# Sliding-window layer: low halves of the odd weight pairs computed on the Pool engine instead of the Vector engine

A Trainium2 kernel in raw Bass, reviewed for correctness before it was run.

## The reference

~~~python
import math
import jax, jax.numpy as jnp
from jax import lax
import numpy as np
D_MODEL = 2048
BATCH = 1
SEQ = 256
DEPTH = 4
N_MIXERS = 3
ROPE_THETA = 10000.0
EPS = 1e-6
NEG = -1e30
DA_QK_DIM = 128
DA_V_DIM = 2 * DA_QK_DIM
DA_HEADS = D_MODEL // DA_V_DIM
DA_WIDTH = DA_HEADS * DA_V_DIM
DA_QBLOCK = 128
DA_IN = 2 * DA_HEADS * DA_QK_DIM * 2 + DA_WIDTH + DA_WIDTH
SW_HEAD_DIM = 64
SW_Q_HEADS = D_MODEL // SW_HEAD_DIM
SW_KV_HEADS = SW_Q_HEADS // 8
SW_GROUP = SW_Q_HEADS // SW_KV_HEADS
SW_WIDTH = SW_Q_HEADS * SW_HEAD_DIM
WINDOW = 128
SW_IN = SW_WIDTH + 2 * SW_KV_HEADS * SW_HEAD_DIM + SW_WIDTH
ML_HEADS = 8
ML_V_DIM = D_MODEL // ML_HEADS
ML_QK_DIM = ML_V_DIM // 2
ML_WIDTH = ML_HEADS * ML_V_DIM
ML_CHUNK = 64
ML_IN = 2 * ML_HEADS * ML_QK_DIM + ML_WIDTH + ML_WIDTH + 2 * ML_HEADS + ML_WIDTH
N_A = (DEPTH + 2) // 3
N_B = (DEPTH + 1) // 3
N_C = DEPTH // 3
kernel_name = "hybrid_diffattn_swa_sink_mlstm_gated"
def rmsnorm(x, g):
    xf = x.astype(jnp.float32)
    y = xf * lax.rsqrt(jnp.mean(xf * xf, axis=-1, keepdims=True) + EPS)
    return (y * g.astype(jnp.float32)).astype(x.dtype)
def rope_tables(positions, dim):
    inv_freq = ROPE_THETA ** (-jnp.arange(0, dim, 2, dtype=jnp.float32) / dim)
    ang = positions.astype(jnp.float32)[..., None] * inv_freq
    return jnp.cos(ang)[:, :, None, :], jnp.sin(ang)[:, :, None, :]
def rope(x, cos, sin):
    half = x.shape[-1] // 2
    x1, x2 = x[..., :half], x[..., half:]
    return jnp.concatenate([x1 * cos - x2 * sin, x2 * cos + x1 * sin], axis=-1).astype(x.dtype)
def diff_attention(h, w_in, w_out, lam, subln_g, cos, sin, lambda_init):
    B, S, _ = h.shape
    H, d, dv = DA_HEADS, DA_QK_DIM, DA_V_DIM
    nq = 2 * H * d
    proj = h @ w_in
    q, k, v, g = jnp.split(proj, [nq, 2 * nq, 2 * nq + DA_WIDTH], axis=-1)
    q = rope(q.reshape(B, S, 2 * H, d), cos, sin) * (d ** -0.5)
    k = rope(k.reshape(B, S, 2 * H, d), cos, sin)
    q = q.reshape(B, S, H, 2, d).transpose(0, 2, 3, 1, 4)
    k = k.reshape(B, S, H, 2, d).transpose(0, 2, 3, 1, 4)
    v = v.reshape(B, S, H, dv).transpose(0, 2, 1, 3)
    lamf = lam.astype(jnp.float32)
    lam_full = (jnp.exp(jnp.sum(lamf[0] * lamf[1])) - jnp.exp(jnp.sum(lamf[2] * lamf[3])) + lambda_init)
    nb = S // DA_QBLOCK
    qb = q.reshape(B, H, 2, nb, DA_QBLOCK, d).transpose(3, 0, 1, 2, 4, 5)
    kpos = jnp.arange(S)
    def attend(args):
        qblk, blk = args
        s = jnp.einsum('bhmqd,bhmkd->bhmqk', qblk, k, preferred_element_type=jnp.float32)
        qpos = blk * DA_QBLOCK + jnp.arange(DA_QBLOCK)
        mask = kpos[None, :] <= qpos[:, None]
        p = jax.nn.softmax(jnp.where(mask, s, NEG), axis=-1)
        pd = p[:, :, 0] - lam_full * p[:, :, 1]
        return jnp.einsum('bhqk,bhkv->bhqv', pd.astype(v.dtype), v, preferred_element_type=jnp.float32)
    o = lax.map(attend, (qb, jnp.arange(nb)))
    o = o.transpose(1, 0, 3, 2, 4).reshape(B, S, H, dv)
    o = rmsnorm(o, subln_g) * (1.0 - lambda_init)
    o = o.reshape(B, S, DA_WIDTH) * jax.nn.silu(g.astype(jnp.float32))
    return o.astype(h.dtype) @ w_out
def sliding_window_attention(h, w_in, w_out, sinks, cos, sin):
    B, S, _ = h.shape
    d, KV, G, W = SW_HEAD_DIM, SW_KV_HEADS, SW_GROUP, WINDOW
    nkv = KV * d
    proj = h @ w_in
    q, k, v, g = jnp.split(proj, [SW_WIDTH, SW_WIDTH + nkv, SW_WIDTH + 2 * nkv], axis=-1)
    q = rope(q.reshape(B, S, SW_Q_HEADS, d), cos, sin) * (d ** -0.5)
    k = rope(k.reshape(B, S, KV, d), cos, sin)
    v = v.reshape(B, S, KV, d)
    nb = S // W
    qb = q.reshape(B, nb, W, KV, G, d)
    kb = k.reshape(B, nb, W, KV, d)
    vb = v.reshape(B, nb, W, KV, d)
    pad = ((0, 0), (1, 0), (0, 0), (0, 0), (0, 0))
    kk = jnp.concatenate([jnp.pad(kb, pad)[:, :-1], kb], axis=2)
    vv = jnp.concatenate([jnp.pad(vb, pad)[:, :-1], vb], axis=2)
    s = jnp.einsum('bnqhgd,bnkhd->bhgnqk', qb, kk, preferred_element_type=jnp.float32)
    qrel = jnp.arange(W)[:, None] + W
    krel = jnp.arange(2 * W)[None, :]
    band = (krel <= qrel) & (qrel - krel < W)
    has_prev = (jnp.arange(nb)[:, None, None] > 0) | (krel[None] >= W)
    mask = band[None] & has_prev
    s = jnp.where(mask[None, None, None], s, NEG)
    sk = sinks.astype(jnp.float32).reshape(KV, G)[None, :, :, None, None, None]
    m = jnp.maximum(jnp.max(s, axis=-1, keepdims=True), sk)
    e = jnp.exp(s - m)
    p = e / (jnp.sum(e, axis=-1, keepdims=True) + jnp.exp(sk - m))
    o = jnp.einsum('bhgnqk,bnkhd->bnqhgd', p.astype(vv.dtype), vv, preferred_element_type=jnp.float32)
    o = o.reshape(B, S, SW_WIDTH) * jax.nn.silu(g.astype(jnp.float32))
    return o.astype(h.dtype) @ w_out
def mlstm(h, w_in, b_gates, w_out, norm_g):
    B, S, _ = h.shape
    H, dk, dv, L = ML_HEADS, ML_QK_DIM, ML_V_DIM, ML_CHUNK
    nqk = H * dk
    proj = h @ w_in
    q, k, v, o, gif, g = jnp.split(
        proj, [nqk, 2 * nqk, 2 * nqk + ML_WIDTH, 2 * nqk + 2 * ML_WIDTH, 2 * nqk + 2 * ML_WIDTH + 2 * H], axis=-1)
    nc = S // L
    def chunks(t, dim):
        return t.reshape(B, nc, L, H, dim).transpose(1, 0, 3, 2, 4)
    qc = chunks(q * (dk ** -0.5), dk)
    kc = chunks(k, dk)
    vc = chunks(v, dv)
    gates = (gif.astype(jnp.float32) + b_gates.astype(jnp.float32)).reshape(B, S, 2, H)
    i_pre = gates[:, :, 0].reshape(B, nc, L, H).transpose(1, 0, 3, 2)
    log_f = jax.nn.log_sigmoid(gates[:, :, 1]).reshape(B, nc, L, H).transpose(1, 0, 3, 2)
    causal = jnp.tril(jnp.ones((L, L), dtype=bool))
    def step(carry, xs):
        C, n, m = carry
        qx, kx, vx, ix, fx = xs
        b = jnp.cumsum(fx, axis=-1)
        logw = jnp.where(causal, b[..., :, None] - b[..., None, :] + ix[..., None, :], NEG)
        log_inter = b + m[..., None]
        m_t = jnp.maximum(log_inter, jnp.max(logw, axis=-1))
        w_intra = jnp.exp(logw - m_t[..., None])
        w_inter = jnp.exp(log_inter - m_t)
        a = jnp.einsum('bhtd,bhsd->bhts', qx, kx, preferred_element_type=jnp.float32) * w_intra
        num = (jnp.einsum('bhts,bhsv->bhtv', a, vx)
               + w_inter[..., None] * jnp.einsum('bhvd,bhtd->bhtv', C, qx))
        den = jnp.sum(a, axis=-1) + w_inter * jnp.einsum('bhd,bhtd->bht', n, qx)
        hx = num / jnp.maximum(jnp.abs(den), jnp.exp(-m_t))[..., None]
        m_new = m_t[..., -1]
        wk = jnp.exp(b[..., -1:] - b + ix - m_new[..., None])
        decay = jnp.exp(b[..., -1] + m - m_new)
        C_new = decay[..., None, None] * C + jnp.einsum('bhs,bhsv,bhsd->bhvd', wk, vx, kx)
        n_new = decay[..., None] * n + jnp.einsum('bhs,bhsd->bhd', wk, kx)
        return (C_new, n_new, m_new), hx
    init = (jnp.zeros((B, H, dv, dk), jnp.float32), jnp.zeros((B, H, dk), jnp.float32),
            jnp.zeros((B, H), jnp.float32))
    _, hs = lax.scan(step, init, (qc, kc, vc, i_pre, log_f))
    hs = hs.transpose(1, 0, 3, 2, 4).reshape(B, S, H, dv)
    hs = rmsnorm(hs, norm_g).reshape(B, S, ML_WIDTH)
    out = hs * jax.nn.sigmoid(o.astype(jnp.float32)) * jax.nn.silu(g.astype(jnp.float32))
    return out.astype(h.dtype) @ w_out
def setup_inputs(seed: int = 0) -> dict:
    key = jax.random.key(seed)
    ks = jax.random.split(key, 16)
    f32 = jnp.float32
    nrm = lambda k, shape, s: jax.random.normal(k, shape, f32) * s
    x = jax.random.normal(ks[0], (BATCH, SEQ, D_MODEL), f32)
    positions = jnp.broadcast_to(jnp.arange(SEQ, dtype=jnp.int32), (BATCH, SEQ))
    norm_g = 1.0 + nrm(ks[1], (DEPTH, D_MODEL), 0.02)
    final_g = 1.0 + nrm(ks[2], (D_MODEL,), 0.02)
    da_w_in = nrm(ks[3], (N_A, D_MODEL, DA_IN), D_MODEL ** -0.5)
    da_w_out = nrm(ks[4], (N_A, DA_WIDTH, D_MODEL), DA_WIDTH ** -0.5)
    da_lambda = nrm(ks[5], (N_A, 4, DA_QK_DIM), 0.1)
    da_subln_g = 1.0 + nrm(ks[6], (N_A, DA_V_DIM), 0.02)
    sw_w_in = nrm(ks[7], (N_B, D_MODEL, SW_IN), D_MODEL ** -0.5)
    sw_w_out = nrm(ks[8], (N_B, SW_WIDTH, D_MODEL), SW_WIDTH ** -0.5)
    sw_sinks = nrm(ks[9], (N_B, SW_Q_HEADS), 0.5)
    ml_w_in = nrm(ks[10], (N_C, D_MODEL, ML_IN), D_MODEL ** -0.5)
    ib = nrm(ks[11], (N_C, ML_HEADS), 0.1)
    fb = 3.0 + nrm(ks[12], (N_C, ML_HEADS), 0.5)
    ml_b_gates = jnp.concatenate([ib, fb], axis=-1)
    ml_w_out = nrm(ks[13], (N_C, ML_WIDTH, D_MODEL), ML_WIDTH ** -0.5)
    ml_norm_g = 1.0 + nrm(ks[14], (N_C, ML_V_DIM), 0.02)
    return {"x": x, "positions": positions, "norm_g": norm_g, "final_g": final_g,
            "da_w_in": da_w_in, "da_w_out": da_w_out, "da_lambda": da_lambda, "da_subln_g": da_subln_g,
            "sw_w_in": sw_w_in, "sw_w_out": sw_w_out, "sw_sinks": sw_sinks,
            "ml_w_in": ml_w_in, "ml_b_gates": ml_b_gates, "ml_w_out": ml_w_out, "ml_norm_g": ml_norm_g}
def reference(x, positions, norm_g, final_g, da_w_in, da_w_out, da_lambda, da_subln_g,
              sw_w_in, sw_w_out, sw_sinks, ml_w_in, ml_b_gates, ml_w_out, ml_norm_g):
    cos_a, sin_a = rope_tables(positions, DA_QK_DIM)
    cos_b, sin_b = rope_tables(positions, SW_HEAD_DIM)
    for i in range(DEPTH):
        hn = rmsnorm(x, norm_g[i])
        kind, j = i % N_MIXERS, i // N_MIXERS
        if kind == 0:
            lambda_init = 0.8 - 0.6 * math.exp(-0.3 * i)
            y = diff_attention(hn, da_w_in[j], da_w_out[j], da_lambda[j], da_subln_g[j],
                               cos_a, sin_a, lambda_init)
        elif kind == 1:
            y = sliding_window_attention(hn, sw_w_in[j], sw_w_out[j], sw_sinks[j], cos_b, sin_b)
        else:
            y = mlstm(hn, ml_w_in[j], ml_b_gates[j], ml_w_out[j], ml_norm_g[j])
        x = x + y.astype(x.dtype)
    return rmsnorm(x, final_g)
_drawn_inputs = setup_inputs
def setup_inputs(seed=0):
    import zlib
    import numpy as np
    out = dict(_drawn_inputs(seed))
    spreads = {}
    factors = {'final_g': 2.766, 'da_subln_g': 4.482, 'sw_sinks': 5.723, 'ml_norm_g': 8.0}
    for name, (base, spread) in spreads.items():
        noise = np.random.default_rng([zlib.crc32(name.encode()), seed]).standard_normal(out[name].shape)
        drawn = base * np.exp(spread * noise) if base else spread * noise
        out[name] = __import__('jax').numpy.asarray(drawn.astype(out[name].dtype))
    for name, factor in factors.items():
        out[name] = (out[name] * factor).astype(out[name].dtype)
    return out
~~~

## The kernel before

This version passed the check below.

Parts that the change does not touch are left out, as marked.

~~~python
import math
from contextlib import ExitStack
import numpy as np
import concourse.bass as bass
from concourse import mybir
P = 128
F32 = mybir.dt.float32
F32R = mybir.dt.float32r
I32 = mybir.dt.int32
ALU = mybir.AluOpType
ACT = mybir.ActivationFunctionType
AX_X = mybir.AxisListType.X
D = 2048
S = 256
T = S // P
KC = D // P
JW = 512
PAIRS = KC // 2
RING = 8
LAG = 4
ITERS = 4
EPS = 1e-6
NEG = -1e30
THETA = 10000.0
MAGIC = 12582912.0
LAYERS = [("da", 0), ("sw", 0), ("ml", 0), ("da", 1)]
NL = len(LAYERS)
HEAD_JOBS = {"da": 0, "sw": 1, "ml": 0}
ITER_JOBS = {"da": 4, "sw": 2, "ml": 4}
ITER_EMPTIED_BY = {"da": ["act", "act", "dve", "dve"], "sw": ["act", "dve"], "ml": ["act", "dve", "act", "dve"]}
OUT_JOBS = D // JW
BLK = 3 * P
# ... lines 33 to 35 left out
TWO = dict(order=out_order((0, 1), (2, 3)), end=(14, 16, 24, 32), sum=(18, 20, 27, 35), write=(22, 24, 31, 39),
           read=(24, 26, 33, 41), split=(24, 26, 33, 40), gain=(20, 22, 29), total=(37,))
THREE = dict(order=out_order((0, 1, 2), (3,)), end=(20, 22, 24, 32), sum=(24, 26, 28, 35), write=(29, 31, 33, 40),
             read=(31, 33, 35, 40), split=(30, 32, 34, 40), gain=(26, 28, 30), total=(37,))
OUT = {"da": THREE, "sw": dict(TWO, split=(24, 26, 33, 37), turn=(33,)), "ml": TWO}
MOVED = {"da": 4, "sw": 3, "ml": 4}
DA = dict(q_evac=11, q_turn=12, q_write=19, q_read=21, q_copy=20, k_evac=19, k_turn=20, k_write=27, k_read=29, k_copy=28,
          v_evac=27, score=25, softmax=29, diff=(31, 33), p_turn=34, p_write=39, p_read=41, p_copy=40, pv=(37, 38), ssq=(41, 42),
          g_tanh=35, gate=36, mix=45, o_write=50, o_read=52, o_split=54, o_split_last=51)
SW = dict(kv_evac=3, sink_set=10, v_stage=14, k_T=5, k_hi=9, k_lo=(10, 13), q_evac=11, q_T=11, q_hi=(15, 16), q_lo=(15, 15, 17, 18),
# ... lines 46 to 48 left out
ML = dict(qk_evac=11, q_turn=12, q_write=17, q_read=19, qk_copy=19, score=(17, 18), decay=(18, 19), weigh=(21, 22),
          v_evac=19, pv=(20, 21), den=25, ssq=26, comb=29, o_tanh=27,
          g_tanh=35, gate=36, mix=37, o_write=43, o_read=45, o_split=45)
COUNTS = {
# ... lines 53 to 106 left out
KINDS = ("start", "da", "sw", "ml")
# ... lines 108 to 118 left out
BASE = _bases()
# ... lines 120 to 129 left out
def _jobs():
    first, loop, out, by = [], [], [], []
    for kind, _ in LAYERS:
        first.append(len(by))
        by += ["act"] * HEAD_JOBS[kind]
        loop.append(len(by))
        by += ITER_EMPTIED_BY[kind] * ITERS
        out.append(len(by))
        by += ["dve"] * OUT_JOBS
    return first, loop, out, by
JOB0, LOOP0, OUT0, EMPTIED_BY = _jobs()
NJOBS = len(EMPTIED_BY)
J0_LAST = NJOBS - 1
def emptied(l, j, i=0):
    who = EMPTIED_BY[j]
    per = ITER_JOBS[LAYERS[l][0]]
    in_loop = LOOP0[l] <= j < OUT0[l]
    step = 2 * sum(w == who for w in EMPTIED_BY[LOOP0[l]:LOOP0[l] + per]) if in_loop else 0
    return who, i * step + 2 * sum(w == who for w in EMPTIED_BY[:j + 1])
class Own:
    def __init__(self, eng, sem):
        self.eng, self.sem, self.n, self.more = eng, sem, 0, 0
    def step(self, instruction):
        instruction.then_inc(self.sem, 1)
        self.n += 1
    def wait(self, but=0):
        self.eng.wait_ge(self.sem, self.more + self.n - but)
    def enter(self, i, per):
        self.at, self.per = self.n, per
        self.more = (i - 1) * per
    def leave(self):
        assert self.n - self.at == self.per, (self.n - self.at, self.per)
        self.n += (ITERS - 2) * self.per
        self.more = 0
OWN_STEPS = {
    ("dve", "da"): 27, ("dve", "sw"): 32, ("dve", "ml"): 13,
    ("pool", "da"): 4, ("pool", "sw"): 0, ("pool", "ml"): 2,
}
class Place:
    def __init__(self, l, phase, i, idx):
        self.l, self.kind, self.phase, self.i, self.idx = l, LAYERS[l][0], phase, i, idx
        self.period = PAIRS * ITER_JOBS[self.kind]
        self.first = isinstance(i, int)
        self.start = l == 0 and phase == "iter" and self.first
    def due(self, when):
        if self.phase == "iter" and when == self.idx:
            return self.i
        if self.phase == "iter" and when == self.idx + self.period and not self.first:
            return self.i - 1
        if self.phase == "out" and when == self.idx + self.period:
            return ITERS - 1
        return None
    def last_due(self, when):
        return ITERS - 1 if self.phase == "out" and when == self.idx + self.period else None
    def loop_due(self, when):
        return None if self.phase == "out" else self.due(when)
    def x_due(self, what):
        if self.phase == "out":
            l, at = self.l, self.idx
        elif self.phase == "iter" and not self.first or self.l == 0:
            return None
        else:
            l = self.l - 1
            at = PAIRS * OUT_JOBS + self.idx + (PAIRS * HEAD_JOBS[self.kind] if self.phase == "iter" else 0)
        places = OUT[LAYERS[l][0]].get(what, ())
        return (l, places.index(at)) if at in places else None
def walk(eng, l, pair, own=None, who=None):
    kind = LAYERS[l][0]
    nj = ITER_JOBS[kind]
    for p in range(PAIRS * HEAD_JOBS[kind]):
        pair(Place(l, "head", None, p), JOB0[l], 0, 0, p)
    for j in range(nj):
        for p in range(PAIRS):
            pair(Place(l, "iter", 0, j * PAIRS + p), LOOP0[l] + j, 0, j, p)
    with eng.Fori(1, ITERS) as i:
        if own:
            own.enter(i, OWN_STEPS[who, kind])
        for j in range(nj):
            for p in range(PAIRS):
                pair(Place(l, "iter", i, j * PAIRS + p), LOOP0[l] + j, i, j, p)
        if own:
            own.leave()
    for j in range(OUT_JOBS):
        for p in range(PAIRS):
            pair(Place(l, "out", None, j * PAIRS + p), OUT0[l] + j, 0, j, p)
def build(nc, x, positions, norm_g, final_g, da_w_in, da_w_out, da_lambda, da_subln_g, sw_w_in, sw_w_out,
          sw_sinks, ml_w_in, ml_b_gates, ml_w_out, ml_norm_g, freqs, out):
    ctx = ExitStack()
    with ctx:
        def sb(name, shape, dt=F32):
            return ctx.enter_context(nc.sbuf_tensor(name, shape, dt))
        def sem(name):
            return ctx.enter_context(nc.semaphore(name))
# ... lines 223 to 225 left out
        with ExitStack() as place:
            raw = place.enter_context(nc.sbuf_tensor("raw", [P, KC, JW], F32))
        w_lo = sb("w_lo", [P, KC, JW], F32R)
        w_hi = sb("w_hi", [P, RING, JW], F32R)
        qs, gs = (sb(n, [P, T, JW]) for n in ("qs", "gs"))
        shared = sb("shared", [P, D])
# ... lines 232 to 273 left out
        PAD = 64
        m_end = sb("m_end", [8, 1])
        exp_nm = sb("exp_nm", [P, T, 8])
        VW = S + 2
        with ExitStack() as place:
            q0 = place.enter_context(nc.sbuf_tensor("q0", [P, 4, P], F32))
            q1_hi, q1_lo = (place.enter_context(nc.sbuf_tensor(n, [P, 4, P], F32R)) for n in ("q1_hi", "q1_lo"))
            kT_hi, kT_lo = (place.enter_context(nc.sbuf_tensor(n, [P, 4, S], F32R)) for n in ("kT_hi", "kT_lo"))
        with ExitStack() as place:
            q_split = place.enter_context(nc.sbuf_tensor("q_split", [P, 8, S], F32R))
            k_all = place.enter_context(nc.sbuf_tensor("k_all", [P, 4, T, 2, P], F32R))
            o_rest = place.enter_context(nc.sbuf_tensor("o_rest", [64, 2, S], F32))
# ... lines 286 to 308 left out
        o_dram = nc.dram_tensor("o_turning", (P, T * JW), F32, kind="Internal").ap()
# ... lines 310 to 312 left out
        q_dram = nc.dram_tensor("q_turning", (P, T * JW), F32, kind="Internal").ap()
        q_rows = q_dram.rearrange("(j n) (t i r) -> n t j i r", j=4, t=T, i=4)
        k_dram = nc.dram_tensor("k_turning", (P, T * JW), F32, kind="Internal").ap()
# ... lines 316 to 320 left out
        def q_chunks(c, t=None, n=None):
            blocks = slice(0, 8) if t is None else slice(4 * t, 4 * t + 4)
            part = q_landed[:, blocks]
            return part[:, :, c, :] if n is None else part[:, :, c:c + n, :].rearrange("p a k r -> p k a r")
        def in_blocks(part):
            return part.rearrange("p k (a r) -> p k a r", r=32)
        x_dram = [nc.dram_tensor(f"x_turning{b}", (P, T * JW), F32, kind="Internal").ap() for b in range(3)]
# ... lines 328 to 331 left out
        p_dram = nc.dram_tensor("p_turning", (P, 2 * BLK), F32, kind="Internal").ap()
# ... lines 333 to 342 left out
        def x_on_pe(l, n):
            return l < 0 or l < NL - 1 and n >= MOVED[LAYERS[l][0]]
        def x_kept(l, n):
            return l == NL - 1 or x_on_pe(l, n)
        def x_tp(l, n):
            use = n if l < 0 else n - MOVED[LAYERS[l][0]]
            return [in_out(l, f"tp_{b}", use) for b in range(2)]
        RUN = T * (PAD + P)
        run_a, run_b = (vs_row[:, RUN * n:RUN * n + RUN].rearrange("p (t n) -> p t n", t=T) for n in range(2))
        F_r, m_r = (gs_row[:, S * n:S * n + S].rearrange("p (t n) -> p t n", t=T) for n in range(2))
        gate_rows = th[0:32, 0, 0:S]
        def bank(name):
            return ctx.enter_context(nc.psum_tensor(name, [P, 512], F32))
        acc = [[bank(f"acc{b}{t}") for t in range(T)] for b in range(2)]
        tp = [bank(f"tp{b}") for b in range(2)]
        sc = [bank(f"sc{b}") for b in range(2)]
        def ml_values(h, t):
            return (sc if t == 0 else tp)[h][:, 0:VW]
        raw_full = [sem(f"raw_full{s}") for s in range(PAIRS)]
        raw_half = [sem(f"raw_half{s}") for s in range(PAIRS)]
        hi_ready, lo_ready = sem("hi_ready"), sem("lo_ready")
        first_in, first_hi, first_lo = sem("first_in"), sem("first_hi"), sem("first_lo")
        pairs_done = sem("pairs_done")
        act_emptied, dve_emptied = sem("act_emptied"), sem("dve_emptied")
        full = {n: sem(n + "_full") for n in ("tp_0", "tp_1", "sc_0", "sc_1")}
        free = {n: sem(n + "_free") for n in ("tp_0", "tp_1", "sc_0", "sc_1")}
        sig = {n: sem(n) for n in COUNTS if n not in full}
        tiles_done = sem("tiles_done")
        x_summed, rstd_ready = sem("x_summed"), sem("rstd_ready")
        dve_own, act_started, pool_own = sem("dve_own"), sem("act_started"), sem("pool_own")
        scores_seen = sem("scores_seen")
        gate_dve, gate_act, picks_ready = sem("gate_dve"), sem("gate_act"), sem("picks_ready")
        x0_in = [sem(f"x0_in{c}") for c in range(2)]
        x_in = [None] + [sem(f"x_in{n}") for n in range(1, OUT_JOBS)]
        gains_in, small_in, wg_in, final_in = sem("gains_in"), sem("small_in"), sem("wg_in"), sem("final_in")
        consts, tables, angles = sem("consts"), sem("tables"), sem("angles")
        y_gained, y_ready, y_act, stored = sem("y_gained"), sem("y_ready"), sem("y_act"), sem("stored")
        SMALL = 16 * 6
        block = ctx.enter_context(nc.Block())
        def wait_emptied(eng, l, j, i=0):
            who, value = emptied(l, j, i)
            eng.wait_ge(act_emptied if who == "act" else dve_emptied, value)
        def scale_col(l, c2):
            kind, j = LAYERS[l]
            at = NL * KC + {"da": 2 * j, "ml": 4}.get(kind, 0) + c2
            return None if kind == "sw" else gcol[:, at:at + 1]
        @block.sync
        def _(sp):
            def load_x(n):
                cols = slice(JW * n, JW * n + JW)
                sp.dma_start(xres[:, :, cols], x[0, :, cols].rearrange("(t p) n -> p t n", p=P)).then_inc(x_in[n], 16)
            def load_first(w):
                for p in range(PAIRS):
                    if p in (2, 3, 5):
                        load_x((p + 1) // 2)
                    if p == LAG:
                        load_small()
                    s = p
                    rows_of = w[P * 2 * p:P * 2 * p + 2 * P, 0:JW].rearrange("(k p) n -> p k n", p=P)
                    if p == 0:
                        sp.dma_start(raw[:, 0, :], rows_of[:, 0]).then_inc(first_in, 16)
                        load_x0(1)
                        sp.dma_start(raw[:, 1, :], rows_of[:, 1]).then_inc(raw_full[0], 16)
                        continue
                    sp.dma_start(raw[:, 2 * s:2 * s + 2, :], rows_of).then_inc(raw_full[s], 16)
            def load_x0(c):
                cols = slice(S * c, S * c + S)
                sp.dma_start(xres[:, :, cols], x[0, :, cols].rearrange("(t p) n -> p t n", p=P)).then_inc(x0_in[c], 16)
            load_x0(0)
# ... lines 412 to 471 left out
            def load_out(w, l):
                for q, (n, p) in enumerate(OUT[LAYERS[l][0]]["order"]):
                    s = q % PAIRS
                    sp.wait_ge(pairs_done, PAIRS * (OUT0[l] - 1) + q + 1)
                    rows_of = w[P * 2 * p:P * 2 * p + 2 * P, :].rearrange("(k p) n -> p k n", p=P)
                    sp.dma_start(raw[:, 2 * s:2 * s + 2, :], rows_of[:, :, JW * n:JW * n + JW]).then_inc(raw_full[s], 16)
                    moves(Place(l, "out", None, q))
                    if l == NL - 1 and q == 2 * PAIRS:
# ... lines 480 to 496 left out
            for l, (kind, n) in enumerate(LAYERS):
                w_in = {"da": da_w_in, "sw": sw_w_in, "ml": ml_w_in}[kind][n]
                w_out = {"da": da_w_out, "sw": sw_w_out, "ml": ml_w_out}[kind][n]
                def iteration(i):
                    J = LOOP0[l] + ITER_JOBS[kind] * i
                    opening = l == 0 and isinstance(i, int)
                    also = [lambda p, j=j: moves(Place(l, "iter", i, PAIRS * j + p)) for j in range(ITER_JOBS[kind])]
                    if kind == "da":
                        for j in range(4):
                            if opening and j == 0:
                                load_first(w_in)
                            else:
                                load(w_in, D * j + JW * i, J + j, also=also[j])
                    elif kind == "sw":
                        load(w_in, JW * i, J, also=also[0])
                        load(w_in, D + JW + JW * i, J + 1, also=also[1])
                    else:
# ... lines 514 to 516 left out
                        load(w_in, 3 * D + 16 + JW * i, J + 3, also=also[3])
                if kind == "sw":
                    load(w_in, D, JOB0[l], also=lambda p: moves(Place(l, "head", None, p)))
                iteration(0)
                with sp.Fori(1, ITERS) as i:
                    iteration(i)
                load_out(w_out, l)
            for t in range(T):
                rows_t = slice(P * t, P * t + P)
                sp.wait_ge(y_ready, 3 * t + 1)
                sp.dma_start(out[0, rows_t, 0:JW], xres[:, t, 0:JW]).then_inc(stored, 16)
# ... lines 528 to 533 left out
        def _(pool):
            own = Own(pool, pool_own)
            def select(ap, compare, fill, base, step, channel):
                pool.affine_select(out=ap, in_=ap, compare_op=compare, fill=fill, base=base,
                                   pattern=[[step, P]], channel_multiplier=channel).then_inc(consts, 1)
            own.step(pool.memset(ident[:], 0.0))
            own.wait()
            select(ident[:], ALU.not_equal, 1.0, 0, -1, 1)
            for t in (masks, mask_ml, x_ss):
                own.step(pool.memset(t[:], 0.0))
            for t in (ones, tri):
                own.step(pool.memset(t[:], 1.0))
            own.step(pool.memset(half_pow[:], -0.5))
            own.step(pool.memset(eps_t[:], EPS))
            for width, t in inv_width.items():
                own.step(pool.memset(t[:], 1.0 / width))
            own.wait()
            for c in (1, 3):
                select(masks[:, P * c:P * c + P], ALU.is_ge, NEG, 0, -1, 1)
            select(masks[:, 2 * P:3 * P], ALU.is_gt, NEG, 0, 1, -1)
            select(mask_ml[:], ALU.is_ge, -NEG, 0, 1, -1)
            select(tri[:], ALU.is_ge, 0.0, 0, 1, -1)
            def inverse_root(to, ms, ss, width):
                n = ms.shape[1]
                own.step(pool.tensor_tensor(ms, ss, inv_width[width][:, 0:n], ALU.mult))
                own.wait()
                own.step(pool.tensor_tensor(ms, ms, eps_t[:, 0:n], ALU.add))
                own.wait()
                return pool.tensor_tensor(to, ms, half_pow[:, 0:n], ALU.pow)
            for l in range(NL):
                pool.wait_ge(x_summed, l + 1)
                inverse_root(rstd[:], x_ms[:], x_sum[:], D).then_inc(rstd_ready, 1)
                pool.wait_ge(rstd_ready, 2 * l + 1)
                pool.tensor_scalar(rstd_half[:], rstd[:], 0.5, 0.0, ALU.mult, ALU.add).then_inc(rstd_ready, 1)
                if l == 0:
                    wg_rows = ml_w_in[0, :, 3 * D:3 * D + 16].rearrange("(k p) n -> p k n", p=P)
                    pool.dma_start(wg_raw[:], wg_rows).then_inc(wg_in, 16)
                if LAYERS[l][0] == "sw":
                    continue
                kind = LAYERS[l][0]
                with pool.Fori(0, ITERS) as i:
                    own.more = i * OWN_STEPS["pool", kind]
                    if kind == "da":
                        for h in range(2):
                            pool.wait_ge(sig["ssq_done"], in_iter(l, "ssq_done", i, 2 * h + 2))
                            inverse_root(o_rs[:, h, :], o_ms[:, h, :], o_ss[:, h, :], S).then_inc(sig["o_rstd"], 1)
                    else:
                        flat = [a[:].rearrange("p a b -> p (a b)") for a in (o_rs, o_ms, o_ss)]
                        pool.wait_ge(sig["ssq_done"], in_iter(l, "ssq_done", i, 4))
                        inverse_root(*flat, S).then_inc(sig["o_rstd"], 1)
                own.more = 0
                own.n += (ITERS - 1) * OWN_STEPS["pool", kind]
            for t in range(T):
                pool.wait_ge(x_summed, NL + t + 1)
                pool.tensor_tensor(rstd[:, t:t + 1], x_ms[:, t:t + 1], half_pow[:, 0:1], ALU.pow).then_inc(rstd_ready, 1)
        @block.scalar
        def _(act):
            def tables_of_angles():
                act.wait_ge(angles, 1)
                for n, (a, b) in enumerate(((cos_a[:], cos_b[:]), (sin_a[:, :, 1, :], sin_b[:, :, 1, :]))):
# ... lines 594 to 841 left out
            def pair(w, j0, i, j, p):
                J = j0 + ITER_JOBS[w.kind] * i
# ... lines 844 to 852 left out
                if w.start and w.idx == 0:
                    act.wait_ge(first_in, 16)
                    act.activation(w_hi[:, 0, :], raw[:, 0, :], ACT.Copy).then_inc(first_hi, 1)
                act.wait_ge(raw_full[p], 16 * J + 16)
                if w.kind == "ml" and w.phase == "iter" and j == 0:
                    act.wait_ge(raw_half[p], i * 16 + 16)
                if not (j0 == 0 and w.first and p < LAG):
                    act.wait_ge(pairs_done, PAIRS * J + p + 1 - LAG)
                q = 2 * (p % LAG)
                if w.start and w.idx == 0:
                    act.activation(w_hi[:, 1, :], raw[:, 1, :], ACT.Copy).then_inc(hi_ready, 1)
                else:
                    act.activation(w_hi[:, q:q + 2, :], raw[:, 2 * p:2 * p + 2, :], ACT.Copy).then_inc(hi_ready, 1)
                if w.kind == "sw":
                    sides[w.kind](w, w.l)
# ... lines 868 to 880 left out
        def _(pe):
# ... lines 882 to 926 left out
            def side_da(w, l):
# ... lines 928 to 936 left out
                for h in range(2):
                    if (i := w.due(DA["pv"][h])) is not None:
                        pe.wait_ge(sig["p_lo"], in_iter(l, "p_lo", i, 1))
                        wait_emptied(pe, l, LOOP0[l] + 2, i)
                        mixed(h, in_iter(l, f"sc_{h}", i, 2))
            def side_sw(w, l):
# ... lines 943 to 1031 left out
            def side_ml(w, l):
                if w.phase == "iter" and w.first:
                    gates(w, l)
                for h in range(2):
# ... lines 1036 to 1041 left out
                    if (i := w.due(ML["pv"][h])) is not None:
                        wait_emptied(pe, l, LOOP0[l] + 1, i)
                        pe.wait_ge(free[f"sc_{h}"], in_iter(l, f"sc_{h}", i, 1))
                        pe.wait_ge(gate_dve, 7)
# ... lines 1046 to 1051 left out
                        last.then_inc(full[f"tp_{h}"], 1)
            sides = {"da": side_da, "sw": side_sw, "ml": side_ml}
            def inputs_ready(w, j, p):
                if w.start and j == 0:
                    pe.wait_ge(free[f"tp_{p % 2}"], in_out(-1, f"tp_{p % 2}", p // 2 + 1))
                    return
                for b in {0: (0, 1), 6: (0,), 7: (1,)}.get(p, ()):
                    name = f"tp_{b}"
                    if w.phase == "out" and j == 0 and w.kind == "sw":
                        pe.wait_ge(sig["ot_done"], in_iter(w.l, "ot_done", ITERS - 2 if p == 0 else ITERS - 1,
                                                           2 if p == 0 else b + 1))
                    elif w.phase == "out" and j == 0:
                        pe.wait_ge(sig["ot_lo"], in_iter(w.l, "ot_lo", ITERS - 2 if p == 0 else ITERS - 1,
                                                         2 if p == 0 else b + 1))
                if w.first_job_of_layer:
                    for b in {6: (0,), 7: (1,)}.get(p, ()) if x_on_pe(w.l - 1, OUT_JOBS - 1) else ():
                        pe.wait_ge(free[f"tp_{b}"], x_tp(w.l - 1, OUT_JOBS - 1)[b] + 1)
                    if p % 2 == 0 and not x_on_pe(w.l - 1, p // 2):
                        pe.wait_ge(sig["x_lo"], in_out(w.l - 1, "x_lo", p // 2 + 1))
            def pair(w, j0, i, j, p):
                J = j0 + ITER_JOBS[w.kind] * i
                w.first_job_of_layer = j0 == JOB0[w.l] and (w.phase == "head" or w.first)
                if w.start and w.idx == 0:
                    pe.wait_ge(first_lo, 1)
                else:
                    pe.wait_ge(lo_ready, PAIRS * J + p + 1)
                slot, whole = 2 * (p % LAG), 2 * p
                if w.phase == "out":
                    j, p = OUT[w.kind]["order"][w.idx]
                    j0 = OUT0[w.l] + j
                b = j0 % 2
                banks = out_bank(w.l, j) if w.phase == "out" else acc[b]
                if p == 0:
                    if banks is tp:
                        for t in range(T):
                            fill_wait(f"tp_{t}", in_out(w.l, f"tp_{t}", 0))
                    elif w.phase == "iter" and not w.first and j < 2:
                        wait_emptied(pe, w.l, j0 + ITER_JOBS[w.kind] - 2, i - 1)
                    elif j0 >= 2:
                        if w.phase == "iter" and not w.first:
                            wait_emptied(pe, w.l, j0 - 2, i)
                        else:
                            l2 = max(n for n in range(NL) if JOB0[n] <= j0 - 2)
                            wait_emptied(pe, l2, j0 - 2, 0)
                inputs_ready(w, j, p)
                hi, lo = (ot_hi, ot_lo) if w.phase == "out" else (xt_hi, xt_lo)
                def chunk(k, t):
                    c = slice(P * t, P * t + P)
                    at, at_lo = (slot + k - 2 * p) % RING, whole + k - 2 * p
                    stop = k == KC - 1 or (j0 == J0_LAST and t == 1 and k == KC - RING - 1)
                    return three(banks[t][:], hi[:, k, c], lo[:, k, c], w_hi[:, at, :], w_lo[:, at_lo, :], k == 0, stop)
                if J0_LAST == j0 and p >= PAIRS - LAG:
                    for k in (2 * p, 2 * p + 1):
                        m = chunk(k, 0)
                    if p == PAIRS - 1:
                        m.then_inc(tiles_done, 1)
                        wait_emptied(pe, NL - 1, J0_LAST - 1)
                        for n in range(2):
                            cols = slice(S * n, S * n + S)
                            for k in range(KC - RING, KC):
                                at, at_lo = (slot + k - 2 * p) % RING, whole + k - 2 * p
                                m = three(acc[1 - b][n][:, 0:S], hi[:, k, P:S], lo[:, k, P:S], w_hi[:, at, cols],
                                          w_lo[:, at_lo, cols], k == KC - RING, k == KC - 1)
                            m.then_inc(tiles_done, 1)
                    return
                for k in (2 * p, 2 * p + 1):
                    if w.start and w.idx == 0 and k == 1:
                        pe.wait_ge(lo_ready, 1)
                    for t in range(T):
                        m = chunk(k, t)
# ... lines 1122 to 1139 left out
        def _(dve):
# ... lines 1141 to 1144 left out
            TWO_PI = 2 * math.pi
# ... lines 1146 to 1148 left out
            LIM = 3.1415925
# ... lines 1150 to 1335 left out
            def mix(l, i, factors):
                wait_emptied(dve, l, LOOP0[l] + 3, i)
                for h in range(2):
                    for t in range(T):
# ... lines 1340 to 1356 left out
            def side_da(w, l):
                n_da = LAYERS[l][1]
                par = LOOP0[l] % 2
                for t in range(T):
                    if (i := w.due(DA["q_evac"] + t)) is not None:
                        wait_emptied(dve, l, LOOP0[l], i)
                        if t == 0 and not (isinstance(i, int) and i == 0):
                            dve.wait_ge(sig["k_written"], in_iter(l, "k_written", i, 0))
                        rope(qs, t, 4, 64, cos_a, sin_a, JW, in_iter(l, "roped", i, t))
                    if (i := w.due(DA["k_evac"] + t)) is not None:
                        wait_emptied(dve, l, LOOP0[l] + 1, i)
                        if t == 0:
                            dve.wait_ge(sig["q_written"], in_iter(l, "q_written", i, 64))
# ... lines 1370 to 1383 left out
                if (i := w.due(DA["k_copy"])) is not None:
                    dve.wait_ge(sig["k_moved"], in_iter(l, "k_moved", i, 16))
                    dve.wait_ge(sig["qk_hi"], in_iter(l, "qk_hi", i, 2))
                    dve.tensor_tensor(in_blocks(kT_lo[:]), k_landed.rearrange("p a k r -> p k a r"),
                                      in_blocks(kT_hi[:].bitcast(F32)), ALU.subtract).then_inc(sig["k_lo"], 1)
                for m in range(4):
                    if (i := w.due(DA["softmax"] + m)) is not None:
# ... lines 1391 to 1433 left out
            def side_sw(w, l):
                par = LOOP0[l] % 2
                for g in range(4):
                    if (i := w.due(SW["o_sum"][g])) is not None:
                        if g == 0:
                            wait_emptied(dve, l, LOOP0[l] + 1, i)
                        dve.wait_ge(full["sc_1"], in_iter(l, "sc_1", i, 1 + g))
                        dve.wait_ge(sig["o_rest"], in_iter(l, "o_rest", i, g + 1))
# ... lines 1442 to 1448 left out
                for t in range(T):
# ... lines 1450 to 1452 left out
                    if (i := w.due(SW["q_evac"] + t)) is not None:
                        wait_emptied(dve, l, LOOP0[l], i)
                        rope(qs, t, 8, 32, cos_b, sin_b, JW, in_iter(l, "roped", i, t))
                if (i := w.due(SW["sink_set"])) is not None:
                    dve.tensor_copy(sink_cur[:], sinks[:, bass.ds(8 * i, 8)]).then_inc(sig["sink_set"], 1)
                if (i := w.due(SW["v_stage"] + 1)) is not None:
                    dve.wait_ge(sig["v_hi"], in_iter(l, "v_hi", i, 1))
                    dve.tensor_tensor(v_both[:, :, 64:P], ks[:, :, bass.ds(64 * i + S, 64)], v_both[:, :, 0:64].bitcast(F32),
                                      ALU.subtract).then_inc(sig["v_staged"], 1)
                for a in range(2):
                    if w.phase == "iter" and w.first and w.idx == SW["k_lo"][a]:
# ... lines 1464 to 1490 left out
                for g in range(2):
                    if (i := w.due(SW["g_scale"][g])) is not None:
                        four = slice(4 * g, 4 * g + 4)
                        wait_emptied(dve, l, LOOP0[l] + 1, i)
                        own.wait()
                        for t in range(T):
# ... lines 1497 to 1513 left out
                for h in range(8):
# ... lines 1515 to 1518 left out
                    if (i := w.due(SW["p_copy"] + 1 + h)) is not None:
# ... lines 1520 to 1522 left out
                        dve.tensor_tensor(sw_p_lo[g % 2][:, b, :], tp[b][:, 0:BLK], sw_p_hi[g % 2][:, b, :].bitcast(F32),
                                          ALU.subtract).then_inc(free[f"tp_{b}"], 1)
                for g in range(2):
                    four = slice(4 * g, 4 * g + 4)
# ... lines 1527 to 1531 left out
                if (i := w.due(SW["gate"])) is not None:
                    dve.wait_ge(pairs_done, PAIRS * (LOOP0[l] + 2 * i + 2))
                    for t in range(T):
                        dve.wait_ge(sig["tanh_done"], in_iter(l, "tanh_done", i, t + 1))
                        dve.scalar_tensor_tensor(gs[:, t, :], th[:, t, :], 1.0, acc[1 - par][t][:], ALU.add, ALU.mult)\
                           .then_inc(dve_emptied, 1)
            def gates(w, l):
# ... lines 1539 to 1589 left out
                if w.idx == 15:
# ... lines 1591 to 1597 left out
                    chain(dve.tensor_copy(hi, top))
                    dve.tensor_tensor(lo, top, hi.bitcast(F32), ALU.subtract).then_inc(gate_dve, 1)
            to_view = scr_flat[:, 4 * BLK:4 * BLK + T * JW].rearrange("p (t n) -> p t n", t=T)
            def side_ml(w, l):
# ... lines 1602 to 1604 left out
                if (i := w.due(ML["q_turn"])) is not None:
                    wait_emptied(dve, l, LOOP0[l], i)
                    q_turn(l, i)
                if (i := w.due(ML["qk_copy"])) is not None:
# ... lines 1609 to 1662 left out
                if (i := w.due(ML["gate"])) is not None:
                    wait_emptied(dve, l, LOOP0[l] + 2, i)
                    gate(l, LOOP0[l] + 4 * i + 3, i, 1 - par, to_view)
                if (i := w.due(ML["mix"])) is not None:
                    own.wait()
                    mix(l, i, comb)
                    o_turn(l, i, 2)
                if (i := w.due(ML["o_split"])) is not None:
                    o_turned_lo(l, i)
            sides = {"da": side_da, "sw": side_sw, "ml": side_ml}
            def final_gain(n):
                dve.wait_ge(final_in, 16)
# ... lines 1675 to 1678 left out
            def add_residual(l, n):
# ... lines 1680 to 1684 left out
                if banks is tp:
                    wait_emptied(dve, l, OUT0[l] + n)
                    for t in range(T):
                        dve.sem_inc(full[f"tp_{t}"])
                        dve.sem_inc(free[f"tp_{t}"])
                if not x_kept(l, n):
                    wait_emptied(dve, l, OUT0[l] + n)
# ... lines 1692 to 1694 left out
            def pair(w, j0, i, j, p):
                J = j0 + ITER_JOBS[w.kind] * i
                if (ln := w.x_due("sum")) is not None:
                    add_residual(*ln)
                if (ln := w.x_due("total")) is not None:
                    sum_squares(ln[0])
                if (ln := w.x_due("split")) is not None:
                    x_turned_lo(*ln)
                if (ln := w.x_due("gain")) is not None and ln[0] == NL - 1:
                    final_gain(ln[1])
                sides[w.kind](w, w.l)
                if w.start and w.idx == 0:
                    dve.wait_ge(first_hi, 1)
                    dve.tensor_tensor(w_lo[:, 0, :], raw[:, 0, :], w_hi[:, 0, :].bitcast(F32), ALU.subtract)\
                       .then_inc(first_lo, 1)
                dve.wait_ge(hi_ready, PAIRS * J + p + 1)
                q = 2 * (p % LAG)
                if w.start and w.idx == 0:
                    dve.tensor_tensor(w_lo[:, 1, :], raw[:, 1, :], w_hi[:, 1, :].bitcast(F32), ALU.subtract)\
                       .then_inc(lo_ready, 1)
                else:
                    two = slice(2 * p, 2 * p + 2)
                    dve.tensor_tensor(w_lo[:, two, :], raw[:, two, :], w_hi[:, q:q + 2, :].bitcast(F32),
                                      ALU.subtract).then_inc(lo_ready, 1)
                if w.start:
                    start_up(w.idx)
            for l in range(NL):
                walk(dve, l, pair, own, "dve")
            last = OUT_JOBS - 1
            dve.wait_ge(y_gained, T * last)
            dve.wait_ge(sig["x_sq"], in_out(NL - 1, "x_sq", 2 * last))
            dve.wait_ge(pairs_done, PAIRS * J0_LAST + PAIRS - LAG)
            part = xres[:, 1, JW * last:]
            chain(dve.tensor_tensor(part, part, acc[J0_LAST % 2][1][:], ALU.add))
            def add_and_square(t, n):
                cols = slice(JW * last + S * n, JW * last + S * n + S)
                part = xres[:, t, cols]
                done = acc[J0_LAST % 2][0][:, S * n:S * n + S] if t == 0 else acc[1 - J0_LAST % 2][n][:, 0:S]
                chain(dve.tensor_tensor(part, part, done, ALU.add))
                so_far, grown = ((x_sum, x_ss[:, :, 3]), (x_ss[:, :, 3], x_ms))[n]
                op = dve.tensor_tensor_reduce(scr[:, n, 0:S], part, part, 1.0 / D, so_far[:, t:t + 1], ALU.mult, ALU.add,
                                              grown[:, t:t + 1])
                if n == 1:
                    op.then_inc(x_summed, 1)
                else:
# ... lines 1740 to 1755 left out
_INS = ["x", "positions", "norm_g", "final_g", "da_w_in", "da_w_out", "da_lambda", "da_subln_g", "sw_w_in", "sw_w_out",
        "sw_sinks", "ml_w_in", "ml_b_gates", "ml_w_out", "ml_norm_g"]
def kernel(**inputs):
    import numpy as _np
    import concourse.bacc as _bacc
    from concourse import mybir as _mybir
    from concourse.bass_utils import run_bass_kernel_spmd as _run
    nc = _bacc.Bacc("TRN2", target_bir_lowering=False, num_devices=1)
    arrays, args = {}, []
# ... lines 1765 to 1767 left out
    for name, a in given.items():
        arrays[f"in_{name}_dram"] = a
        args.append(nc.dram_tensor(f"in_{name}_dram", a.shape, _mybir.dt.from_np(a.dtype), kind="ExternalInput").ap())
    args.append(nc.dram_tensor("out_0_dram", (1, S, D), F32, kind="ExternalOutput").ap())
# ... lines 1772 to 1775 left out
~~~

## The change

In the sliding-window layer's iterations the Vector engine carries RoPE, softmax and gating as well as the subtraction `raw - w_hi` that makes every pair's low half. Pool is idle in that layer, so it takes the odd pairs and counts them on a new semaphore `lo_pool`. For those pairs the Vector engine only advances `lo_ready`, so its numbering stays valid for all later jobs. TensorE waits for both counts before it uses an odd pair.

~~~diff
--- before.py
+++ after.py
@@ -192,8 +192,11 @@
             l = self.l - 1
             at = PAIRS * OUT_JOBS + self.idx + (PAIRS * HEAD_JOBS[self.kind] if self.phase == "iter" else 0)
         places = OUT[LAYERS[l][0]].get(what, ())
         return (l, places.index(at)) if at in places else None
+POOL_PAIRS = PAIRS // 2
+def pool_makes_lo(w, p):
+    return w.kind == "sw" and w.phase == "iter" and p % 2 == 1
 def walk(eng, l, pair, own=None, who=None):
     kind = LAYERS[l][0]
     nj = ITER_JOBS[kind]
     for p in range(PAIRS * HEAD_JOBS[kind]):
@@ -360,8 +363,9 @@
             return (sc if t == 0 else tp)[h][:, 0:VW]
         raw_full = [sem(f"raw_full{s}") for s in range(PAIRS)]
         raw_half = [sem(f"raw_half{s}") for s in range(PAIRS)]
         hi_ready, lo_ready = sem("hi_ready"), sem("lo_ready")
+        lo_pool = sem("lo_pool")
         first_in, first_hi, first_lo = sem("first_in"), sem("first_hi"), sem("first_lo")
         pairs_done = sem("pairs_done")
         act_emptied, dve_emptied = sem("act_emptied"), sem("dve_emptied")
         full = {n: sem(n + "_full") for n in ("tp_0", "tp_1", "sc_0", "sc_1")}
@@ -559,8 +563,13 @@
                 own.wait()
                 own.step(pool.tensor_tensor(ms, ms, eps_t[:, 0:n], ALU.add))
                 own.wait()
                 return pool.tensor_tensor(to, ms, half_pow[:, 0:n], ALU.pow)
+            def rest(J, p):
+                two, q = slice(2 * p, 2 * p + 2), 2 * (p % LAG)
+                pool.wait_ge(hi_ready, PAIRS * J + p + 1)
+                pool.tensor_tensor(w_lo[:, two, :], raw[:, two, :], w_hi[:, q:q + 2, :].bitcast(F32), ALU.subtract)\
+                    .then_inc(lo_pool, 1)
             for l in range(NL):
                 pool.wait_ge(x_summed, l + 1)
                 inverse_root(rstd[:], x_ms[:], x_sum[:], D).then_inc(rstd_ready, 1)
                 pool.wait_ge(rstd_ready, 2 * l + 1)
@@ -568,8 +577,15 @@
                 if l == 0:
                     wg_rows = ml_w_in[0, :, 3 * D:3 * D + 16].rearrange("(k p) n -> p k n", p=P)
                     pool.dma_start(wg_raw[:], wg_rows).then_inc(wg_in, 16)
                 if LAYERS[l][0] == "sw":
+                    for j in range(ITER_JOBS["sw"]):
+                        for p in range(1, PAIRS, 2):
+                            rest(LOOP0[l] + j, p)
+                    with pool.Fori(1, ITERS) as i:
+                        for j in range(ITER_JOBS["sw"]):
+                            for p in range(1, PAIRS, 2):
+                                rest(LOOP0[l] + ITER_JOBS["sw"] * i + j, p)
                     continue
                 kind = LAYERS[l][0]
                 with pool.Fori(0, ITERS) as i:
                     own.more = i * OWN_STEPS["pool", kind]
@@ -1074,8 +1090,10 @@
                 if w.start and w.idx == 0:
                     pe.wait_ge(first_lo, 1)
                 else:
                     pe.wait_ge(lo_ready, PAIRS * J + p + 1)
+                if pool_makes_lo(w, p):
+                    pe.wait_ge(lo_pool, POOL_PAIRS * (J - LOOP0[w.l]) + p // 2 + 1)
                 slot, whole = 2 * (p % LAG), 2 * p
                 if w.phase == "out":
                     j, p = OUT[w.kind]["order"][w.idx]
                     j0 = OUT0[w.l] + j
@@ -1713,10 +1731,13 @@
                     dve.tensor_tensor(w_lo[:, 1, :], raw[:, 1, :], w_hi[:, 1, :].bitcast(F32), ALU.subtract)\
                        .then_inc(lo_ready, 1)
                 else:
                     two = slice(2 * p, 2 * p + 2)
-                    dve.tensor_tensor(w_lo[:, two, :], raw[:, two, :], w_hi[:, q:q + 2, :].bitcast(F32),
-                                      ALU.subtract).then_inc(lo_ready, 1)
+                    if pool_makes_lo(w, p):
+                        dve.sem_inc(lo_ready)
+                    else:
+                        dve.tensor_tensor(w_lo[:, two, :], raw[:, two, :], w_hi[:, q:q + 2, :].bitcast(F32),
+                                          ALU.subtract).then_inc(lo_ready, 1)
                 if w.start:
                     start_up(w.idx)
             for l in range(NL):
                 walk(dve, l, pair, own, "dve")
~~~

## The check

The check is the build for the chip, then a run in the instruction-level simulator with its race detector on. The run must end, and the outputs must be finite and agree with the reference within bounds. The ways it can end:

A. it passes
B. a data race: two accesses to the same memory (SBUF, PSUM or DRAM) that nothing orders, a PSUM bank conflict among them
C. a semaphore race: a wait that different increments can meet, or an increment or clear that is not ordered with a wait and can change what the wait sees
D. deadlock or hang: instructions wait on each other for ever, whether the build finds the cycle, the simulator stops, or the run times out
E. NaN or inf turns up in an output or on the way
F. wrong values: finite, but they differ from the reference by more than the check allows
G. a read of memory that was never written or still holds another tile's data, or an access out of bounds
H. the build refuses the kernel: no space, an operand or instruction that the hardware rules do not allow, or a check of the builder such as low-precision accumulation
I. the chip stops the program with an error

## The review, before the run

**Numbers.** `_jobs()` gives the sw layer head job 20, loop jobs 21 to 28 and out jobs 29 to 32. When job 21 starts, `lo_ready` and `hi_ready` should each end the head job at 8*21 = 168.

**`lo_pool` counts: safe.** Pool does p = 1, 3, 5, 7 for two jobs, once outside and three times inside `Fori(1, ITERS)`, which makes 32 increments. TensorE waits for `POOL_PAIRS * (J - LOOP0[w.l]) + p // 2 + 1`, which runs 1..4, 5..8, up to 32. The wait comes before `p` is rebound for the out phase, and `pool_makes_lo` excludes head and out. Only Pool increments it, always from the subtraction itself.

**`raw`, `w_lo`, `w_hi` reuse: safe on the Pool side.**
- ACT rewrites a `w_hi` slot after `pairs_done` reaches `PAIRS * J + p + 1 - LAG`.
- The visible weight load refills `raw` after the pair one job earlier.
- An odd pair's `pairs_done` now follows TensorE's `lo_pool` wait, so Pool has finished reading and writing.
- Pool starts behind `pool.wait_ge(hi_ready, PAIRS * J + p + 1)`, hence behind ACT and the DMA.
- `raw` leaves its `ExitStack` just before the equally sized `w_lo` is allocated, so the subtraction is probably in place. Equal indices make that harmless.

**Deadlock: none found.** Pool enters the sw rests after `x_summed` reaches 2. `total=(37,)` puts that at head pair 5 on the Vector engine, before any Pool pair is due. Pool's later waits belong to later layers.

**Shapes, ports, numerics: safe as far as visible.** The operands match the old instruction, none is in PSUM, and each Q7 core stays on its own partitions. An F32R output from Pool is the one unproven dtype. Sharing an SBUF interface with the Vector engine costs only time.

**`lo_ready`: least trust.** Before, every increment came from a Vector subtraction on completion. Now the odd pairs do

`dve.sem_inc(lo_ready)`

which has no engine work attached. The Trainium skill's PSUM page says a sequencer-only increment waits for earlier instructions to be dispatched, not completed, so it is no completion signal.

Trace job 21:
- Pair 0 issues its `tensor_tensor(...).then_inc(lo_ready, 1)`, meant to raise 168 to 169. It covers 1024 fp32 columns, more than a microsecond by the skill's VectorE timing.
- Pair 1 waits for `hi_ready` 170. ACT may produce that once `pairs_done` is 168 + 2 - 4 = 166, so it can already be there when the Vector engine is behind.
- Nothing then holds the `sem_inc`. It can raise `lo_ready` to 169 while pair 0's subtraction is running.
- TensorE's wait for pair 0 is `lo_ready` >= 169. Either increment meets it. If the bare one does, TensorE reads `w_lo[:, 0:2]` while the Vector engine writes it.

Pair 0 is even, so no `lo_pool` wait covers it. The same holds at every even/odd step: four per job, eight jobs, less those where `side_sw` makes the Vector engine wait, before the bare increment, for work that it issued after the subtraction.

Could something order the two? The `hi_ready` wait concerns ACT only. `own.wait()` calls in `side_sw` follow `dve_own` and occur only at some pairs. No line waits on `lo_ready` before the `sem_inc`.

The existing bare increments in `add_residual` are preceded by `wait_emptied(dve, l, OUT0[l] + n)`, a wait by the Vector engine on its own completed work. The `chain` and `own.wait` discipline likewise shows that program order on this engine is not taken as completion. The new site has no counterpart.

Two unordered increments able to satisfy one wait is a semaphore race; the unordered `w_lo` access is its consequence and could be reported instead. It passes only if the checker orders a bare increment after earlier Vector work.

Chances: A 19%, B 14%, C 58%, D 2%, E 1%, F 2%, G 1%, H 2%, I 1%.

Forecast: C

## The result

The version failed with a semaphore race.

~~~text
SemaphoreRace: DVE (I-11332) increments semaphore 117:lo_ready from 169 to 170 and is not ordered after PE (I-6102)'s wait for it >= 167, which can be met by DVE (I-11319) (incremented it to 167) and also by this update: on hardware the wait may pass after either.
~~~

## The repair

A later version passed the same check. Against the failing version:

~~~diff
--- before.py
+++ after.py
@@ -190,18 +190,23 @@
             return None
         else:
             l = self.l - 1
             at = PAIRS * OUT_JOBS + self.idx + (PAIRS * HEAD_JOBS[self.kind] if self.phase == "iter" else 0)
         places = OUT[LAYERS[l][0]].get(what, ())
         return (l, places.index(at)) if at in places else None
 POOL_PAIRS = PAIRS // 2
 def pool_makes_lo(w, p):
     return w.kind == "sw" and w.phase == "iter" and p % 2 == 1
+def made_by_pool(w, j, p):
+    if w.kind == "sw" and w.phase == "iter":
+        return POOL_PAIRS * j + p // 2
+    last = max((n for n in range(NL) if LAYERS[n][0] == "sw"))
+    return POOL_PAIRS * ITER_JOBS["sw"] * ITERS if w.l > last or w.l == last and w.phase == "out" else 0
 def walk(eng, l, pair, own=None, who=None):
     kind = LAYERS[l][0]
     nj = ITER_JOBS[kind]
     for p in range(PAIRS * HEAD_JOBS[kind]):
         pair(Place(l, "head", None, p), JOB0[l], 0, 0, p)
     for j in range(nj):
         for p in range(PAIRS):
             pair(Place(l, "iter", 0, j * PAIRS + p), LOOP0[l] + j, 0, j, p)
     with eng.Fori(1, ITERS) as i:
@@ -1083,22 +1088,25 @@
                     for b in {6: (0,), 7: (1,)}.get(p, ()) if x_on_pe(w.l - 1, OUT_JOBS - 1) else ():
                         pe.wait_ge(free[f"tp_{b}"], x_tp(w.l - 1, OUT_JOBS - 1)[b] + 1)
                     if p % 2 == 0 and not x_on_pe(w.l - 1, p // 2):
                         pe.wait_ge(sig["x_lo"], in_out(w.l - 1, "x_lo", p // 2 + 1))
             def pair(w, j0, i, j, p):
                 J = j0 + ITER_JOBS[w.kind] * i
                 w.first_job_of_layer = j0 == JOB0[w.l] and (w.phase == "head" or w.first)
                 if w.start and w.idx == 0:
                     pe.wait_ge(first_lo, 1)
+                elif pool_makes_lo(w, p):
+                    pe.wait_ge(lo_pool, i * (POOL_PAIRS * ITER_JOBS["sw"]) + (POOL_PAIRS * j + p // 2 + 1))
+                elif w.kind == "sw" and w.phase == "iter":
+                    per = (PAIRS - POOL_PAIRS) * ITER_JOBS["sw"]
+                    pe.wait_ge(lo_ready, i * per + (PAIRS * j0 + p + 1 - made_by_pool(w, j, p)))
                 else:
-                    pe.wait_ge(lo_ready, PAIRS * J + p + 1)
-                if pool_makes_lo(w, p):
-                    pe.wait_ge(lo_pool, POOL_PAIRS * (J - LOOP0[w.l]) + p // 2 + 1)
+                    pe.wait_ge(lo_ready, PAIRS * J + p + 1 - made_by_pool(w, j, p))
                 slot, whole = 2 * (p % LAG), 2 * p
                 if w.phase == "out":
                     j, p = OUT[w.kind]["order"][w.idx]
                     j0 = OUT0[w.l] + j
                 b = j0 % 2
                 banks = out_bank(w.l, j) if w.phase == "out" else acc[b]
                 if p == 0:
                     if banks is tp:
                         for t in range(T):
@@ -1726,21 +1734,19 @@
                     dve.tensor_tensor(w_lo[:, 0, :], raw[:, 0, :], w_hi[:, 0, :].bitcast(F32), ALU.subtract)\
                        .then_inc(first_lo, 1)
                 dve.wait_ge(hi_ready, PAIRS * J + p + 1)
                 q = 2 * (p % LAG)
                 if w.start and w.idx == 0:
                     dve.tensor_tensor(w_lo[:, 1, :], raw[:, 1, :], w_hi[:, 1, :].bitcast(F32), ALU.subtract)\
                        .then_inc(lo_ready, 1)
                 else:
                     two = slice(2 * p, 2 * p + 2)
-                    if pool_makes_lo(w, p):
-                        dve.sem_inc(lo_ready)
-                    else:
+                    if not pool_makes_lo(w, p):
                         dve.tensor_tensor(w_lo[:, two, :], raw[:, two, :], w_hi[:, q:q + 2, :].bitcast(F32),
                                           ALU.subtract).then_inc(lo_ready, 1)
                 if w.start:
                     start_up(w.idx)
             for l in range(NL):
                 walk(dve, l, pair, own, "dve")
             last = OUT_JOBS - 1
             dve.wait_ge(y_gained, T * last)
             dve.wait_ge(sig["x_sq"], in_out(NL - 1, "x_sq", 2 * last))
~~~

## Which parts matter

Each of these was run through the same check:

- only the part of the repair at lines 199 to 199 (from `def walk(eng, l, pair, own=None, who=None):`) of the failing version: failed with a semaphore race, as before
- only the part of the repair at lines 1735 to 1737 (from `if pool_makes_lo(w, p):`) of the failing version: deadlocked ("DeadlockException: Deadlock detected! / simulate(): machine quiescent with 36 timeline(s) still parked — deadlock: /   core 0 I-11356: parked on SemWait { wait: SyncWait { sync_type: semaphore, id: 116, ant_name: Some("hi_ready"), wait_mode: sem_ge_imm, wait_value: Some(177), wait_reg: None }, receive_overhead_ns: 7 }")
- the repair without its part at lines 1092 to 1095 (from `else:`) of the failing version: deadlocked ("DeadlockException: Deadlock detected! / simulate(): machine quiescent with 36 timeline(s) still parked — deadlock: /   core 0 I-11356: parked on SemWait { wait: SyncWait { sync_type: semaphore, id: 116, ant_name: Some("hi_ready"), wait_mode: sem_ge_imm, wait_value: Some(177), wait_reg: None }, receive_overhead_ns: 7 }")
- the repair without its part at lines 1735 to 1737 (from `if pool_makes_lo(w, p):`) of the failing version: failed with a semaphore race, as before

## Why

The fault is `dve.sem_inc(lo_ready)` in the Vector engine's `pair`, which stands in for the subtraction at odd sw pairs. Every other increment of `lo_ready` is attached to a subtraction and comes when that subtraction completes. The bare one has no engine work behind it. No line shown makes the Vector engine wait, at every odd pair, for its earlier subtractions before issuing it.

The numbers fit the tool's message. Pair p of job J should bring `lo_ready` to `PAIRS * J + p + 1`. The sw head job is job 20, so its pairs 6 and 7 bring 167 and 168. Job 21 pair 0 brings 169, and pair 1 is the first bare increment, from 169 to 170.

What holds that increment back is `dve.wait_ge(hi_ready, PAIRS * J + p + 1)`, with value 170. ACT makes that count after `pairs_done` reaches 168 + 2 - 4 = 166, when TensorE has finished head pair 5. TensorE's wait for head pair 6, `lo_ready` >= 167, comes after that point.

The increment is therefore ordered after neither that wait nor the completion of the subtraction meant to meet it. If it came while the count stood at 166, it would let TensorE past that wait before `w_lo[:, 12:14]` was ready. Head pair 6 also waits for `x_lo` in `inputs_ready`, and the last of the `split` places, 40, falls at job 21 pair 0, after that subtraction in program order. By the same arithmetic the wait for 169 is open too, and at job 21 pair 0 `inputs_ready` adds no wait. The tool names the earlier of the two.

The repair deletes the bare increment, so `lo_ready` counts only completed Vector subtractions. An odd pair is gated by `lo_pool` alone, which Pool raises from its own subtraction. This is a cure: `lo_ready` and `lo_pool` are now each raised only by the work they stand for.

The new TensorE waits are needed because the numbering changes. Job 21 now brings 169 to 172, and job 22 pair 0 brings 173. The repaired wait for that pair is 176 + 1 - 4 = 173. For job 23 pair 0 it is 8 + 169 = 177, and for the first out pair it is 233 - 32 = 201, which is 168 + 32 + 1. `made_by_pool` only supplies these offsets.

The partial runs agree.
- The helper alone, and the repair with the bare increment kept, both fail with the same race. The increment is the cause.
- Dropping the increment while keeping the old waits deadlocks, in both runs that do so, with `hi_ready` 177 unmet.

The deadlock can be counted out. In job 21 the Vector engine now raises `lo_ready` only to 172, at pair 6. TensorE finishes pair 3, so `pairs_done` is 172, and then waits at pair 4 for the old value 173.

ACT finishes job 21 pair 7, giving `hi_ready` 176. At job 22 pair 0 it needs `pairs_done` 173. The Vector engine, also at job 22 pair 0, waits for `hi_ready` 177 before the subtraction that would bring 173. TensorE waits for the Vector engine, the Vector engine for ACT, and ACT for TensorE.

Keeping the shared numbering and making the Vector engine wait for its last subtraction before the bare increment might also serve (not run).

In the simulated run the increment took `lo_ready` from 169 to 170, so it overtook no earlier one; the checker reports a possibility. The evidence does not show what the outputs would have been.

## On a chip

It could do harm: the Trainium skill's PSUM page says a semaphore increment on a sequencer instruction can fire when earlier engine work is only dispatched, so TensorE could read part of `w_lo` before the subtraction has written it and give wrong sums without an error. How often that would happen is not shown, and no chip run is given.

## The review in hindsight

The review named the line, the mechanism and the letter. The deciding step was to ask what orders `dve.sem_inc(lo_ready)` after the subtraction of the pair before. It found the `hi_ready` wait, which concerns ACT, and `own.wait()` calls at only some pairs, and it contrasted the site with `add_residual`, where `wait_emptied` comes first.

It listed too few of the open waits. It wrote "TensorE's wait for pair 0 is `lo_ready` >= 169. Either increment meets it." and then "The same holds at every even/odd step: four per job, eight jobs." This takes only the wait of the pair just before each bare increment as open.

Its own figure, `pairs_done` 166, already showed more. TensorE need only have finished head pair 5, so the wait for 167 in the head job is open as well, and it is the one that the tool reported.

## What to carry to other kernels

When work moves to another engine and the old engine keeps a bare increment so that the numbering holds, check what orders that increment after the old engine's earlier completions. If nothing does, it can meet any earlier wait on the same semaphore, as far back as the cross-engine backpressure allows. Let each engine count its own completed work on its own semaphore and renumber every later wait in the same change: here, dropping the increment without renumbering deadlocked.
